# A change to a kernel

A Trainium2 kernel in raw Bass. Each change is traced through the code before it is run; then its result is given, and at the end why.

## The inputs

From the reference program:

~~~python
D_MODEL = 1024
BATCH = 1
SEQ = 256
DEPTH = 2
HEAD_DIM = 64
A_HEADS = 4
IDX_HEADS = 8
IDX_DIM = 64
DSA_TOPK_MAX = 256
DSA_IDX_SCALE = (IDX_HEADS ** -0.5) * (IDX_DIM ** -0.5)
B_HEADS = 4
MOBA_BLOCK = 256
MOBA_TOPK = 3
MOBA_Q_CHUNK = 64
C_HEADS = 8
Q_BLOCK = 128
D_FF = 2816
ROPE_THETA = 10000.0
RMS_EPS = 1e-6
A_WIDTH = A_HEADS * HEAD_DIM
B_WIDTH = B_HEADS * HEAD_DIM
C_WIDTH = C_HEADS * HEAD_DIM
MIX_WIDTH = A_WIDTH + B_WIDTH + C_WIDTH
IN_SIZES = (A_WIDTH, HEAD_DIM, HEAD_DIM, IDX_HEADS * IDX_DIM, IDX_DIM, IDX_HEADS,
            B_WIDTH, B_WIDTH, B_WIDTH,
            C_WIDTH, C_WIDTH, C_WIDTH, C_HEADS, C_WIDTH)
IN_WIDTH = sum(IN_SIZES)
POOL_WIDTH = 512
POOL_WINDOWS = (2, 4, 8, 16)
POOL_GROUPS = len(POOL_WINDOWS)
POOL_GROUP_DIM = POOL_WIDTH // POOL_GROUPS
GLA_HEADS = 4
GLA_DK = 64
GLA_DV = 128
GLA_KEY_WIDTH = GLA_HEADS * GLA_DK
GLA_VAL_WIDTH = GLA_HEADS * GLA_DV
GLA_GATE_RANK = 16
GLA_GATE_TAU = 16.0
GLA_CHUNK = 64
MLA_HEADS = 8
def setup_inputs(seed=0):
    out = dict(first_inputs(seed))
    for name, value in second_inputs(seed + 1).items():
        if name != "x":
            out[name + "_2"] = value
    return out
def setup_inputs(seed=0):
    import zlib
    import numpy as np
    out = dict(_drawn_inputs(seed))
    spreads = {}
    factors = {'a_q_norm': 3.562,
     'a_k_norm': 3.149,
     'b_q_norm': 3.802,
     'b_k_norm': 4.117,
     'c_q_norm': 3.568,
     'c_k_norm': 3.326,
     'norm_post_mix_2': 2.733,
     'norm_post_ffn_2': 3.663,
     'pool_scale_2': 3.296,
     'gla_norm_2': 5.078,
     'mla_q_norm_2': 8.0,
     'mla_kv_norm_2': 8.0}
    for name, (base, spread) in spreads.items():
        noise = np.random.default_rng([zlib.crc32(name.encode()), seed]).standard_normal(out[name].shape)
        drawn = base * np.exp(spread * noise) if base else spread * noise
        out[name] = __import__('jax').numpy.asarray(drawn.astype(out[name].dtype))
    for name, factor in factors.items():
        out[name] = (out[name] * factor).astype(out[name].dtype)
    return out
~~~

## The kernel

This version passes the check below. Parts that the changes do not touch are left out, as marked.

~~~python
from contextlib import ExitStack
import math
import numpy as np
import concourse.bass as bass
from concourse import mybir
F32 = mybir.dt.float32
F32R = mybir.dt.float32r
BF16 = mybir.dt.bfloat16
I32 = mybir.dt.int32
U32 = mybir.dt.uint32
ALU = mybir.AluOpType
ACT = mybir.ActivationFunctionType
AX_X = mybir.AxisListType.X
P = 128
SEQ, D, DEPTH = 256, 1024, 2
TT = SEQ // P
KC = D // P
F = 2816
STEPS = F // 256
EPS = 1e-6
NEG = -1e30
RING = 3
STATS_FFN, STATS_MIX, POST_ROW = 6, 0, 6
PART = 2048
# ... lines 25 to 29 left out
C_Q, I_Q, A_Q, A_K, A_V, I_K, I_W, C_F, C_K, C_V, B_Q, B_K, C_G, B_V = (
    sum(n for _, _, n in MIX1[:i]) for i in range(len(MIX1)))
# ... lines 32 to 65 left out
    for g, (name, c, n, kc) in enumerate(groups):
# ... lines 67 to 107 left out
GAIN_OF = [("ffn1_norm", 0), ("mix_norm", 0), ("ffn2_norm", 0), ("ffn1_norm", 1), ("mix_norm", 1), ("ffn2_norm", 1),
           ("norm_pre_mix_2", 0), ("norm_pre_ffn_2", 0), ("norm_pre_mix_2", 1), ("norm_pre_ffn_2", 1),
           ("norm_post_mix_2", 0), ("norm_post_ffn_2", 0), ("norm_post_mix_2", 1), ("norm_post_ffn_2", 1)]
POST_GAIN = {6: 10, 7: 11, 8: 12, 9: 13}
# ... lines 112 to 121 stand in the diff
def program_parts():
    parts, stages = [], []
    for l in range(DEPTH):
        for tag in ("f1", "mix", "f2"):
            stages.append((tag, l, len(parts)))
            if tag == "mix":
                parts += [("w_in", l, k * P, kc, c, n) for c, n, k, kc in WIN1]
                parts += [("w_out", l, k * P, kc, c, n) for c, n, k, kc in WOUT1]
            else:
                f = "ffn1" if tag == "f1" else "ffn2"
                parts += ffn_parts(f + "_w_gate", 0, f + "_w_up", 0, f + "_w_down", l)
    for l in range(DEPTH):
        stages.append(("mix2", l, len(parts)))
# ... lines 135 to 145 stand in the diff
H_BEFORE = [KC * r - 3 * sum(t == "mix2" for t, _, _ in STAGES[:r]) + 3 * sum(t == "ff2" for t, _, _ in STAGES[:r]) for r in range(len(STAGES))]
CHUNKWISE = [s > 0 and STAGES[s - 1][0] in ("mix2", "ff2") for s in range(len(STAGES))]
CHUNKS = [sum({"mix": 7, "mix2": 6}.get(t, 4) for t, _, _ in STAGES[:s]) for s in range(len(STAGES))]
SQUARES = [KC + KC * s + KC * POSTS_BEFORE[s] for s in range(len(STAGES))]
# ... lines 150 to 155 left out
def build(nc, w, out):
    with ExitStack() as ctx:
# ... lines 158 to 162 left out
        hid_hl = nc.alloc_sbuf_tensor_at("hid_hl", [P, FF, 2, SEQ], F32R, offset=arena_at)
# ... lines 164 to 167 left out
        w_hi = sb("w_hi", [P, RING, PART], F32R)
        w_lo = sb("w_lo", [P, RING, PART], F32R)
        h = sb("h", [P, KC, SEQ])
        x_hl = sb("x_hl", [P, KC, 2, SEQ], F32R)
        rows = sb("rows", [P, TT, D])
# ... lines 173 to 181 left out
        gains = sb("gains", [P, 14, KC])
        small1 = sb("small1", [P, DEPTH, SMALL1_W])
        small2 = sb("small2", [P, SMALL2_W])
        ps = ctx.enter_context(nc.psum_tensor("ps", [P, 8, 512], F32))
# ... lines 186 to 189 left out
        ident = cst("ident")
# ... lines 191 to 195 left out
        def sem(name):
            return ctx.enter_context(nc.semaphore(name))
        raw_in = [sem(f"raw_in{i}") for i in range(RING)]
        high_ready, low_ready, part_used = sem("high_ready"), sem("low_ready"), sem("part_used")
        const_in, tables_in, gains_in, setup_done = sem("const_in"), sem("tables_in"), sem("gains_in"), sem("setup_done")
        gains_scaled = sem("gains_scaled")
        x_in = [sem(f"x_in{i}") for i in range(4)]
        pad_set, first_hi, first_lo = sem("pad_set"), sem("first_hi"), sem("first_lo")
        first_in, second_in = [sem(f"first_in{i}") for i in range(3)], sem("second_in")
        small1_in, small2_in, pos_in = sem("small1_in"), sem("small2_in"), sem("pos_in")
        ang_set, sin_set, dve_step, pool_step = sem("ang_set"), sem("sin_set"), sem("dve_step"), sem("pool_step")
        chunk_done, h_ready, xhi_ready, xlo_ready = sem("chunk_done"), sem("h_ready"), sem("xhi_ready"), sem("xlo_ready")
        sq_ready, acc_ready, sum_done, mean_ready = sem("sq_ready"), sem("acc_ready"), sem("sum_done"), sem("mean_ready")
        root_ready, bcast_done = sem("root_ready"), sem("bcast_done")
        gained_ready, sets_clear = sem("gained_ready"), sem("sets_clear")
# ... lines 211 to 216 stand in the diff
            "proj_ready", "normed", "rope_ready", "cqk_ready", "qkT_done", "qkT_ready",
            "idx_done", "relu_ready", "idx_used", "mask_ready", "absz_ready", "ln_ready", "logf_ready",
            "cum_done", "aug_ready", "scores_done", "max_ready", "exp_ready", "pT_done", "pT_ready", "o_done",
# ... lines 220 to 227 left out
        def view(buf, i):
            _, _, _, kc, _, n = PARTS[i]
            return buf[:, i % RING, 0:kc * n].rearrange("p (k n) -> p k n", k=kc)
# ... lines 231 to 233 left out
        def piece_hi(act, i, q):
            a, n = piece(i, q)
            last = q == (3, 1)[i]
            act.wait_ge(raw_in[i] if last else (first_in[q], second_in)[i], 16)
            nc.scalar.copy(w_hi[:, i, a:a + n], raw[:, i, a:a + n]).then_inc(high_ready if last else first_hi, 1)
        def piece_lo(dve, i, q):
            a, n = piece(i, q)
            last = q == (3, 1)[i]
            dve.wait_ge(high_ready if last else first_hi, i + 1 if last else 3 * i + q + 1)
            nc.vector.tensor_tensor(w_lo[:, i, a:a + n], raw[:, i, a:a + n], w_hi[:, i, a:a + n].bitcast(F32),
                                    ALU.subtract).then_inc(low_ready if last else first_lo, 1)
        def split_hi(act, i):
            if i >= NP_:
                return
            act.wait_ge(raw_in[i % RING], 16 * (i // RING + 1))
            if i >= RING:
                act.wait_ge(part_used, i - RING + 1)
            nc.scalar.copy(w_hi[:, i % RING, 0:n_of(i)], raw[:, i % RING, 0:n_of(i)]).then_inc(high_ready, 1)
        def split_lo(dve, i):
            if i >= NP_:
                return
            dve.wait_ge(high_ready, i + 1)
            s, n = i % RING, n_of(i)
            nc.vector.tensor_tensor(w_lo[:, s, 0:n], raw[:, s, 0:n], w_hi[:, s, 0:n].bitcast(F32),
                                    ALU.subtract).then_inc(low_ready, 1)
        def wait_chunk(engine, s, c):
            tag, _, i0 = STAGES[s]
            if tag == "mix":
                if c == KC - 1:
                    engine.wait_ge(part_used, i0 + 19)
                else:
                    engine.wait_ge(chunk_done, CHUNKS[s] + c + 1)
            elif tag == "mix2":
                if c % 4 == 3:
                    engine.wait_ge(part_used, i0 + len(MIX2) + 2 + c // 4 + 1)
                else:
                    engine.wait_ge(chunk_done, CHUNKS[s] + 3 * (c // 4) + c % 4 + 1)
            elif c % 2:
                engine.wait_ge(part_used, i0 + 2 * STEPS + 3 * (c // 2) + 3)
            else:
                engine.wait_ge(chunk_done, CHUNKS[s] + c // 2 + 1)
        def pair_banks(p):
# ... lines 276 to 281 stand in the diff
            return x_hl[:, c, 0, :]
        def x_lo(c):
            return x_hl[:, c, 1, :]
        def region(a, shape):
            n = int(np.prod(shape))
            v = arena[:, a:a + n]
            if len(shape) == 2:
                v = v.rearrange("p (a b) -> p a b", a=shape[0])
            elif len(shape) == 3:
                v = v.rearrange("p (a b c) -> p a b c", a=shape[0], b=shape[1])
            return v
# ... lines 293 to 298 stand in the diff
        p1, pT1 = region(10656, (4, SEQ)), region(11680, (2, 512))
        log_f = region(10656, (TT, P))
        qkT = region(12704, (20, SEQ))
        rope_a, rope_b = region(17824, (576,)), region(17824 + 576, (576,))
        q_aug = ([proj[:, x // 2, C_Q + SEQ * (x % 2):C_Q + SEQ * (x % 2) + SEQ] for x in range(4)] +
                 [proj[:, x // 2, I_Q + SEQ * (x % 2):I_Q + SEQ * (x % 2) + SEQ] for x in range(1, 4)] + [rows[:, 0, 0:SEQ]])
# ... lines 305 to 324 left out
        eps_ms, rstd, post = stat[:, 2:4], stat[:, 4:6], stat[:, 6:8]
        group_ss, group_rs = stat[:, 8:44], stat[:, 44:80]
# ... lines 327 to 350 left out
        def batches1():
# ... lines 352 to 355 left out
            for name, qb, kb, vc, h0, gate, shared in (("c", 12, 16, C_V, 0, True, False), ("c", 12, 16, C_V, 4, True, False),
                                                       ("a", 0, 2, A_V, 0, False, True), ("b", 8, 10, B_V, 0, False, False)):
                for qt in range(TT):
                    nk = (qt + 1) * P
                    mix0 = {"a": 0, "b": 256, "c": 512}[name] + 64 * h0
                    out_.append(dict(
                        kind=name, qt=qt, nk=nk, scale=1.0, p=p1, pT=pT1,
# ... lines 363 to 368 left out
        def batches2():
            out_ = []
            for h0 in (0, 4):
                for qt in range(TT):
                    nk = (qt + 1) * P
                    out_.append(dict(
                        kind="m", qt=qt, nk=nk, scale=96 ** -0.5, p=p2, pT=pT2,
# ... lines 376 to 384 left out
        IDX_BANK, IDX_LAST = (2, 3, 0, 2, 3, 0, 3, 2), (None, None, None, 0, 1, 2, 4, 3)
        IDX_UNITS = [(qt, [par + 4 * half, par + 4 * half + 2]) for qt in range(TT) for half in range(2) for par in range(2)]
        @block.sync
        def _(sp):
            for q in range(4):
                sp.dma_start(h[:, 2 * q:2 * q + 2, :], w["x_t"][:, 2 * q:2 * q + 2, :]).then_inc(x_in[q], 16)
                a, n = piece(0, q)
                sp.dma_start(raw[:, 0, a:a + n], w["parts"][0, :, a:a + n]).then_inc(raw_in[0] if q == 3 else first_in[q], 16)
            for q in range(2):
                a, n = piece(1, q)
                sp.dma_start(raw[:, 1, a:a + n], w["parts"][1, :, a:a + n]).then_inc((second_in, raw_in[1])[q], 16)
            for i in range(2, NP_):
                if i >= RING:
                    sp.wait_ge(low_ready, i - RING + 1)
                sp.dma_start(raw[:, i % RING, 0:n_of(i)], w["parts"][i, :, 0:n_of(i)]).then_inc(raw_in[i % RING], 16)
                for tag, l, i0 in STAGES:
# ... lines 401 to 410 stand in the diff
            return nc.tensor.matmul(out_, a_lo, b_hi, start=False, stop=stop, skip_group_check=True)
        def matmul_pair(bank, w_h, w_l, hl, start, stop):
            nc.tensor.matmul(ps[:, bank, :], w_h, hl.rearrange("p x n -> p (x n)"), start=start, stop=False, skip_group_check=True)
            return nc.tensor.matmul(ps[:, bank, 0:SEQ], w_l, hl[:, 0, :], start=False, stop=stop, skip_group_check=True)
        def matmul_run(bank, kc, w_h, w_l, hl, start, stop):
            for c in range(kc):
                nc.tensor.matmul(ps[:, bank, :], w_h(c), hl(c).rearrange("p x n -> p (x n)"), start=start and c == 0, stop=False, skip_group_check=True)
            for c in range(kc):
# ... lines 419 to 421 left out
        def _(pe):
            due = Due()
            def part_ready(i):
                pe.wait_ge(low_ready, i + 1)
            def warm_up(n, bank=1):
                for _ in range(n):
                    nc.tensor.matmul(ps[:, bank, :], unsel[:, 0, 0:P], unsel[:, :, :].rearrange("p a b -> p (a b)"), start=True, stop=True,
                                     skip_group_check=True)
# ... lines 430 to 435 left out
            def closing_sum(bank, s):
# ... lines 437 to 440 left out
                warm_up(1)
# ... lines 442 to 446 left out
            def to_rows(bank, col):
                for t in range(TT):
# ... lines 449 to 454 stand in the diff
                h0 = due("hidlo_ready", STEPS) - STEPS
                stats_at = 1 if i0 and not CHUNKWISE[s] else 2
                if CHUNKWISE[s]:
                    part_ready(i0 + 1)
                    for c in range(KC):
                        pe.wait_ge(xlo_ready, x0 + c + 1)
                        for p in range(2):
                            hi, lo = view(w_hi, i0 + p), view(w_lo, i0 + p)
# ... lines 463 to 465 left out
                            if c == KC - 1:
                                m.then_inc(part_used, 1)
                for p in range(2 * CHUNKWISE[s], 2 * STEPS):
# ... lines 469 to 471 left out
                    if p >= 3:
                        pe.wait_ge(up_free, u0 + p - 2)
                    hi, lo = view(w_hi, i), view(w_lo, i)
# ... lines 475 to 477 left out
                    else:
                        order = []
                        for f in range(2):
                            if p == stats_at and f == 1:
                                pe.wait_ge(const_in, 16)
                                stats_sum(STATS_FFN)
# ... lines 484 to 489 stand in the diff
                        if i == 0 and c % 2 == 0 and f == 0:
                            pe.wait_ge(*((first_lo, c // 2 + 1) if c < 6 else (low_ready, 1)))
                        if i == 1 and c % 4 == 0 and f == 0:
                            pe.wait_ge(*((first_lo, 4) if c == 0 else (low_ready, 2)))
                        if p == 0 and f == 0:
                            pe.wait_ge(xlo_ready, x0 + c + 1)
# ... lines 496 to 501 stand in the diff
                    for n, (k0, kc) in enumerate(DOWN):
                        i = i0 + 2 * STEPS + 3 * q + n
                        part_ready(i)
                        hi, lo = view(w_hi, i), view(w_lo, i)
                        for c in range(2):
                            if q == 0 and c == 0:
                                pe.wait_ge(hidlo_ready, h0 + (k0 + kc) // 2)
# ... lines 509 to 512 left out
                            else:
                                m = matmul_run(down_bank(2 * q + c), kc, lambda k: hi[:, k, c * P:(c + 1) * P], lambda k: lo[:, k, c * P:(c + 1) * P],
                                               lambda k: hid_hl[:, k0 + k, :, :], k0 == 0, n == 2)
                            if n == 2 and c == 0:
                                m.then_inc(chunk_done, 1)
                        m.then_inc(part_used, 1)
                if post_norm:
                    closing_sum(STATS_FFN, s)
# ... lines 521 to 528 stand in the diff
                    for c in range(n):
                        m = nc.tensor.transpose(ps[:, bank + (c if singly else c // 2), (c % 2) * SEQ + t * P:(c % 2) * SEQ + (t + 1) * P],
                                                src[:, t, o + c * P:o + (c + 1) * P], ident)
# ... lines 532 to 537 left out
            def project_by_chunk(i, banks, chunks, o, opens, closes, ready):
                part_ready(i)
                n = PARTS[i][5]
                hi, lo = view(w_hi, i), view(w_lo, i)
# ... lines 542 to 547 left out
                m.then_inc(part_used, 1)
            def project(i, banks, chunks, o=0, opens=True, closes=True, free=None, ready=None, x=whole_x, between=None):
# ... lines 550 to 553 left out
                hi, lo = view(w_hi, i), view(w_lo, i)
# ... lines 555 to 565 left out
                m.then_inc(part_used, 1)
# ... lines 567 to 575 left out
            def project_out(i0, parts, m, ready=None, read=None, held={}, stops={}, x=parts_of(m_hl), singly=False):
                i = i0 + m
                c0, n_all, k0, kc = parts[m]
                part_ready(i)
                hi, lo = view(w_hi, i), view(w_lo, i)
                last = m == 3 or parts is WO2 and m == 2
                for n in range(n_all // P):
# ... lines 583 to 589 left out
                    for k in range(kc):
# ... lines 591 to 598 left out
                        mm = nc.tensor.matmul(mixer_out(c), hs[1], m_hi, start=False, stop=last and k == kc - 1, skip_group_check=True)
                    if last and n < n_all // P - 1:
                        mm.then_inc(chunk_done, 1)
                mm.then_inc(part_used, 1)
# ... lines 603 to 638 left out
            def mixer1(s, i0):
# ... lines 640 to 651 left out
                def index_scores(u):
# ... lines 653 to 656 left out
                    for x, hd in enumerate(hds):
                        r = slice(64 * (hd % 2), 64 * (hd % 2) + 64)
                        mm = nc.tensor.matmul(ps[:, IDX_BANK[u], x * SEQ:x * SEQ + nk], qkT[r, 3 + hd // 2, qt * P:(qt + 1) * P],
                                              qkT[r, 7, 0:nk], start=True, stop=True, skip_group_check=True)
                    mm.then_inc(S["idx_done"], 1)
# ... lines 662 to 756 left out
            def mixer2(s, l, i0):
# ... lines 758 to 947 left out
                pe.wait_ge(root_ready, due("root_ready"))
# ... lines 949 to 964 left out
        def _(act):
            due = Due()
            def next_x(s, c, wait=True):
                if wait:
                    act.wait_ge(h_ready, due("h_ready"))
                nc.scalar.activation(x_hi(c), h[:, c, :], ACT.Copy, scale=gains[:, s, c:c + 1]).then_inc(xhi_ready, 1)
            def square(src, c):
                nc.scalar.activation(squares[:, c, :], src, ACT.Square).then_inc(sq_ready, 1)
            def post_gain(s, c, src):
                nc.scalar.activation(gained[:, c, :], src, ACT.Copy, scale=gains[:, POST_GAIN[s], c:c + 1]).then_inc(gained_ready, 1)
            def turned_hi(mdue, n, gain, dst, o=0, bank=0, singly=False):
                for c in range(n):
                    if c % 2 == 0:
                        act.wait_ge(S["turn_done"], mdue("turn_done"))
                    m = nc.scalar.activation(dst[:, o + c, 0, :], ps[:, bank + (c if singly else c // 2), (c % 2) * SEQ:(c % 2 + 1) * SEQ], ACT.Copy,
# ... lines 980 to 988 stand in the diff
                    square(h[:, c, :], c)
                    square(h[:, c + 1, :], c + 1)
            def ffn(s, i0, post_norm):
                due("root_ready")
                for p in range(2 * STEPS):
                    early = s == 0 or CHUNKWISE[s]
                    if not (early and p in (1, 2)):
                        split_hi(act, i0 + p + 3)
# ... lines 997 to 1002 left out
                    else:
                        act.wait_ge(hid_ready, due("hid_ready"))
                        nc.scalar.copy(hid_hl[:, p - 1:p + 1, 0, :], u_tmp.rearrange("p (f n) -> p f n", f=2)).then_inc(hidhi_ready, 1)
                    if s == 0 and p == 2:
                        act.dma_start(pos_i[:, :], w["pos"]).then_inc(pos_in, 16)
                        act.dma_start(const[:, SETUP_W:], w["const"][:, SETUP_W:]).then_inc(tables_in, 16)
                        act.dma_start(small1[:, :, :], w["small1"]).then_inc(small1_in, 16)
                        act.dma_start(small2[:, :], w["small2"][0]).then_inc(small2_in, 16)
                    if s == 0 and p == 6:
# ... lines 1012 to 1021 stand in the diff
                    for c in (2 * q, 2 * q + 1):
                        if post_norm and q == KC // 2 - 1:
                            wait_chunk(act, s, c)
                            square(ps[:, down_bank(c), 0:SEQ], c)
                        elif post_norm:
                            act.wait_ge(h_ready, due("h_ready"))
# ... lines 1028 to 1047 left out
            def batch_weights(batches, i):
# ... lines 1049 to 1052 left out
                for k in range(4):
                    x = slot_of(k)
                    nc.scalar.activation(b["p"][:, x, 0:b["nk"]], score_bank(k, b["nk"]), ACT.Exp, bias=neg_max(i)[:, x:x + 1],
                                         scale=b["scale"], accum_out=row_sum(i)[:, k:k + 1]).then_inc(S["exp_ready"], 1)
            def batch_turned(batches, i):
                act.wait_ge(S["pT_done"], pT_before[i] + 2)
                nc.scalar.copy(batches[i]["pT"][:, 1, :], ps[:, 3, :]).then_inc(S["pT2_ready"], 1)
            def evacuate(i0, m):
# ... lines 1061 to 1063 left out
                act.wait_ge(part_used, i0 + m + 1)
                if g == 0:
                    act.wait_ge(root_ready, due("root_ready"))
# ... lines 1067 to 1069 left out
            def mixer1(s, l, i0):
# ... lines 1071 to 1075 left out
                def group_squares(c0, n):
                    sq = ffn_tmp[:, 0:2 * n].rearrange("p (t n) -> p t n", t=TT)
                    for t in range(TT):
                        nc.scalar.activation(sq[:, t, :], proj[:, t, c0:c0 + n], ACT.Square).then_inc(S["gsq_ready"], 1)
# ... lines 1080 to 1124 left out
                def after_part(m):
                    last = groups_of(WIN1)[m][1]
# ... lines 1127 to 1167 left out
                    if m == 13:
                        act.wait_ge(S["proj_ready"], 7)
                        for t in range(TT):
                            gate = proj[:, t, C_G:C_G + 512]
                            nc.scalar.activation(gate, gate, ACT.Sigmoid).then_inc(S["gate_ready"], 1)
# ... lines 1173 to 1188 left out
            def mixer2(s, l, i0):
# ... lines 1190 to 1213 left out
                def evac_keys(m):
                    _, c0, _, _, _, g, _ = MIX2[m]
                    h0 = c0 // P
# ... lines 1217 to 1225 left out
                def row_squares(c0, n, seen, col):
                    act.wait_ge(S["proj_ready"], seen)
                    for t in range(TT):
                        nc.scalar.activation(ffn_tmp[:, t * n:(t + 1) * n], proj2[:, t, c0:c0 + n], ACT.Square,
                                             accum_out=group_ss[:, col + t:col + t + 1]).then_inc(S["gsq_ready"], 1)
                def copy_heads(u, bank):
# ... lines 1232 to 1234 left out
                    nc.scalar.copy(dst[0:96, x:x + 2, :].rearrange("p a b -> p (a b)"), ps[0:96, bank, :]).then_inc(S["headT_ready"], 1)
                def within_part(m):
                    if m == 4:
                        act.wait_ge(S["a1T_done"], 1)
                        nc.scalar.copy(a1T[0:16, :], ps[0:16, 2, 0:SEQ]).then_inc(S["a1T_ready"], 1)
# ... lines 1240 to 1246 left out
                    if m == 13:
                        act.wait_ge(S["go_done"], 2)
                        for par in (1, 0):
                            if par == 0:
                                act.wait_ge(S["go_used"], 2)
                            nc.scalar.activation(ffn_tmp[:, 512 * par:512 * par + 512], ps[:, 2 + par, :], ACT.Square).then_inc(S["gosq_ready"], 1)
# ... lines 1253 to 1259 left out
                def after_part(m):
# ... lines 1261 to 1268 left out
                    if m == 10:
                        for x, dst in enumerate((q_decT, k_invT)):
                            act.wait_ge(S["gT_done"], x + 1)
                            nc.scalar.copy(dst.rearrange("p a b -> p (a b)"), ps[:, x, :]).then_inc(S["gT_ready"], 1)
# ... lines 1273 to 1302 left out
                    if m == 21:
                        for x in range(2):
                            act.wait_ge(S["poolT_done"], x + 1)
                            nc.scalar.copy(pdT[:, 2 * x:2 * x + 2, :].rearrange("p a b -> p (a b)"), ps[:, 2 + x, :]).then_inc(S["poolT_ready"], 1)
# ... lines 1307 to 1332 left out
            act.dma_start(gains[:, :, :].rearrange("p a b -> p (a b)"), w["gains"]).then_inc(gains_in, 16)
# ... lines 1334 to 1359 left out
        def _(dve):
            due = Due()
            chain = [0]
            def step(ins):
                chain[0] += 1
                ins.then_inc(dve_step, 1)
                dve.wait_ge(dve_step, chain[0])
            def inverse_root(mdue, dst, sums_, n):
                nc.vector.tensor_scalar(dst, sums_, 1 / n, EPS, ALU.mult, ALU.add).then_inc(S["gmean"], 1)
# ... lines 1369 to 1382 left out
            def token_roots(bank):
                dve.wait_ge(sum_done, due("sum_done"))
                step(nc.vector.tensor_scalar(eps_ms, ps[:, bank, 0:TT], EPS / D, EPS * EPS, ALU.mult, ALU.add))
                nc.vector.tensor_scalar(rstd, ps[:, bank, 0:TT], 1 / D, EPS, ALU.mult, ALU.add).then_inc(mean_ready, 1)
# ... lines 1387 to 1389 left out
            def post_norm(s, bank, scaled, part, after, added=0):
                for c in range(added, KC - 1):
                    if c == 3:
                        split_lo(dve, part)
# ... lines 1394 to 1396 left out
                if scaled:
                    nc.vector.scalar_tensor_tensor(post, ps[:, bank, 0:TT], 1 / D, eps_ms, ALU.mult, ALU.add).then_inc(mean_ready, 1)
                else:
# ... lines 1400 to 1406 stand in the diff
                        dve.wait_ge(gained_ready, due("gained_ready"))
                    g = gained[:, c:c + n, :]
                    nc.vector.tensor_tensor(g, g, row.unsqueeze(1).to_broadcast([P, n, SEQ]), ALU.mult).then_inc(dve_step, 1)
                    chain[0] += 1
                    return chain[0]
# ... lines 1412 to 1426 stand in the diff
                take(1, 1, at1)
                at = times_row(2, 2)
                next_x_lo(s + 1, 1)
                for c in range(2, KC, 2):
                    take(c, 2, at)
                    if c < KC - 2:
                        at = times_row(c + 2, 2)
# ... lines 1434 to 1438 left out
                for n in (4, 2):
                    step(nc.vector.tensor_tensor(squares[:, 0:n, :], squares[:, 0:n, :], squares[:, n:2 * n, :], ALU.add))
                nc.vector.tensor_tensor(acc, squares[:, 0, :], squares[:, 1, :], ALU.add).then_inc(acc_ready, 1)
            def turned_lo(mdue, n, gain, dst, o=0, bank=0, singly=False):
                for c in range(n):
                    if singly or c % 2 == 0:
                        dve.wait_ge(S["thi_ready"], mdue("thi_ready"))
                    m = nc.vector.scalar_tensor_tensor(dst[:, o + c, 1, :], ps[:, bank + (c if singly else c // 2), (c % 2) * SEQ:(c % 2 + 1) * SEQ],
# ... lines 1447 to 1452 stand in the diff
                    b = pair_banks(p)
                    taken = STEPS * FFN_BEFORE[s] + p // 2
                    if taken and p % 2 == 0:
                        dve.wait_ge(hid_ready, taken)
                    elif taken:
                        dve.wait_ge(hidlo_ready, taken)
                    return nc.vector.tensor_reduce(dst.rearrange("p (f n) -> p f n", f=2), ps[:, b:b + 2, :].rearrange("p b (x n) -> p b n x", x=2),
                                                   AX_X, ALU.add).then_inc(up_free, 1)
                def scaled_gate(j):
                    dve.wait_ge(up_free, 2 * STEPS * FFN_BEFORE[s] + 2 * j + 1)
                    g2 = g_tmp.rearrange("p (f n) -> p f n", f=2)
                    nc.vector.tensor_tensor(g2, g2, row_b.unsqueeze(1).to_broadcast([P, 2, SEQ]), ALU.mult).then_inc(scaled_ready, 1)
                def hidden(j):
                    dve.wait_ge(up_free, 2 * STEPS * FFN_BEFORE[s] + 2 * j + 2)
                    dve.wait_ge(silu_ready, due("silu_ready"))
                    nc.vector.tensor_tensor(u_tmp, g_tmp, u_tmp, ALU.mult).then_inc(hid_ready, 1)
                def hidden_lo(j):
                    dve.wait_ge(hidhi_ready, due("hidhi_ready"))
                    nc.vector.tensor_tensor(hid_hl[:, 2 * j:2 * j + 2, 1, :], u_tmp.rearrange("p (f n) -> p f n", f=2),
                                            hid_hl[:, 2 * j:2 * j + 2, 0, :].bitcast(F32), ALU.subtract).then_inc(hidlo_ready, 1)
# ... lines 1473 to 1494 left out
                for j in range(1, STEPS):
# ... lines 1496 to 1501 left out
                    split_lo(dve, i0 + 2 * j + 4)
# ... lines 1503 to 1505 left out
                        in_half_turns(j - 5)
                    if s == 0 and j in (7, 8):
                        narrowed(j - 7)
# ... lines 1509 to 1514 stand in the diff
                        add_square(KC - 3, KC - 2)
                        split_lo(dve, i0 + 2 * STEPS + 3 * q + 3)
                        split_lo(dve, i0 + 2 * STEPS + 3 * q + 4)
                        break
                    split_lo(dve, i0 + 2 * STEPS + 3 * q + 3)
                    if q < KC // 2 - 1:
                        split_lo(dve, i0 + 2 * STEPS + 3 * q + 4)
                    for c in (2 * q, 2 * q + 1):
# ... lines 1523 to 1526 left out
                        if post_norm_:
                            m.then_inc(h_ready, 1)
# ... lines 1529 to 1533 left out
                        nc.vector.tensor_tensor(h[:, c, :], h[:, c, :], t, ALU.add).then_inc(h_ready, 1)
# ... lines 1535 to 1551 left out
            def batch_maxima(batches, i):
# ... lines 1553 to 1560 left out
                nc.vector.tensor_scalar(mx, mx, -b["scale"], None, ALU.mult).then_inc(S["max_ready"], 1)
# ... lines 1562 to 1564 left out
            def batch_values(batches, i):
# ... lines 1566 to 1569 left out
                nc.vector.tensor_tensor(b["out"].rearrange("p (a b) -> p a b", a=4), ps[:, 2, 0:256].rearrange("p (a b) -> p a b", a=4),
                                        r_inv.unsqueeze(2).to_broadcast([P, 4, 64]), ALU.mult).then_inc(S["o_ready"], 1)
            def mixer1(s, l, i0):
# ... lines 1573 to 1578 left out
                def head_means(heads_):
# ... lines 1580 to 1582 left out
                    nc.vector.tensor_scalar(group_rs[:, 0:n], group_ss[:, 0:n], 1 / 64, EPS, ALU.mult, ALU.add).then_inc(S["gmean"], 1)
# ... lines 1584 to 1596 left out
                def add_index(u):
# ... lines 1598 to 1600 left out
                    for x, hd in enumerate(hds):
                        base_ = negmask[:, SEQ - nk:SEQ] if (u % 4, x) == (0, 0) else score[:, qt, 0:nk]
                        ins = nc.vector.scalar_tensor_tensor(score[:, qt, 0:nk], relu_r[:, u % 2, x, 0:nk], w_idx[:, qt, hd:hd + 1],
# ... lines 1604 to 1626 left out
                def within_part(m):
# ... lines 1628 to 1640 left out
                    if m == 14:
                        for t in range(TT):
# ... lines 1643 to 1645 left out
                            nc.vector.tensor_tensor(c, c, proj[:, t, C_G:C_G + 512], ALU.mult).then_inc(S["gated"], 1)
                    top_rounds({10: 4, 11: 4, 13: 2}.get(m, 0))
                def after_part(m):
                    if m in (1, 7):
                        head_means(8)
                    if m == 5:
# ... lines 1652 to 1656 left out
                        nc.vector.scalar_tensor_tensor(z_abs, z_f, -1.0, z_f, ALU.mult, ALU.max).then_inc(S["absz_ready"], 1)
# ... lines 1658 to 1673 left out
                    if m == 6:
# ... lines 1675 to 1677 left out
                        nc.vector.tensor_scalar(log_f[:, :, 32:40], log_f[:, :, 0:8], -1.0, None, ALU.mult).then_inc(S["logf_ready"], 1)
# ... lines 1679 to 1713 left out
            def mixer2(s, l, i0):
# ... lines 1715 to 1782 left out
                def branch(n):
# ... lines 1784 to 1786 left out
                    gate = gates[:, :, g * D + 512 * m:g * D + 512 * (m + 1)]
# ... lines 1788 to 1898 left out
        def _(pool):
            due = Due()
            chain = [0]
            def step(ins):
                chain[0] += 1
                ins.then_inc(pool_step, 1)
                pool.wait_ge(pool_step, chain[0])
# ... lines 1906 to 1915 left out
            def token_roots(v):
                pool.wait_ge(mean_ready, due("mean_ready"))
                nc.gpsimd.tensor_tensor(v, v, cst("minus_half").to_broadcast([P, v.shape[1]]), ALU.pow).then_inc(root_ready, 1)
# ... lines 1919 to 1927 left out
            for s, (tag, l, i0) in enumerate(STAGES):
                token_roots(rstd)
                if s and STAGES[s - 1][0] in ("mix", "mix2"):
                    pool.wait_ge(hidlo_ready, STEPS * FFN_BEFORE[s] + 3)
# ... lines 1932 to 1964 left out
                if tag == "mix2":
# ... lines 1966 to 1976 left out
                    for t in range(TT):
                        q = qf[:, t, :].rearrange("p (h n) -> p h n", n=96)[:, :, 64:96].rearrange("p h (x n) -> p h x n", x=2)
# ... lines 1979 to 1985 stand in the diff
        return a.reshape(KC, P).T
    a = {k: np.asarray(v) for k, v in inputs.items()}
    a["w_in"] = a["w_in"][:, :, MIX1_FROM]
    a["w_in_2"] = a["w_in_2"][:, :, MIX2_FROM]
    parts = np.zeros((NP_, P, PART), np.float32)
    for i, (name, l, r0, kc, c0, n) in enumerate(PARTS):
        t = a[name][l, r0:r0 + kc * P, c0:c0 + n]
        parts[i, :, 0:kc * n] = t.reshape(kc, P, n).transpose(1, 0, 2).reshape(P, kc * n)
    small1 = np.zeros((P, DEPTH, SMALL1_W), np.float32)
    small2 = np.zeros((DEPTH, P, SMALL2_W), np.float32)
    for l in range(DEPTH):
        for g, name in enumerate(("a_q_norm", "a_k_norm", "b_q_norm", "b_k_norm", "c_q_norm", "c_k_norm")):
            small1[:, l, 64 * g:64 * g + 64] = a[name][l]
        small1[:, l, 384:392] = a["forget_bias"][l]
        small1[:, l, 392:394] = np.stack([np.tile(a[n][l], 2) for n in ("c_q_norm", "c_k_norm")], 1)
        small2[l, :, 0:256] = a["b_gla_a_2"][l]
        small2[l, 0:16, 256:512] = a["w_gla_a2_2"][l]
        small2[l, :, 512:1024] = a["w_pool_2"][l].transpose(1, 0, 2).reshape(P, 512)
        small2[l, :, 1024:1028] = a["pool_scale_2"][l].reshape(4, P).T
        small2[l, :, 1028:1032] = a["gla_norm_2"][l].reshape(4, P).T
# ... lines 2006 to 2012 stand in the diff
    from concourse.bass_utils import run_bass_kernel_spmd
    nc = bacc.Bacc("TRN2", target_bir_lowering=False, num_devices=1)
    arrays, aps = {}, {}
    for name, v in lay_out(inputs).items():
# ... lines 2017 to 2023 stand in the diff
~~~

## The check

Each version is built for the chip and then run in the instruction-level simulator with its race detector on. The run must end, and the outputs must be finite and agree with the reference within bounds. A version can fail by a data race, a semaphore race, a deadlock, NaN or inf, wrong values, a read of memory that it has not written, or a refusal by the build. The simulator fills memory that was never written with NaN and refuses most reads of bytes that still belong to an earlier tile.

## Change 1, to the kernel above

~~~diff
--- before.py
+++ after.py
@@ -112,10 +112,13 @@
 SMALL1_W, SMALL2_W = 394, 1037
 FF = F // P
 DOWN = ((0, 8), (8, 6), (14, 8))
-def ffn_parts(gate, gate0, up, up0, down, l):
+DOWN_ROWS = ((0, 4), (4, 4), (8, 4), (12, 4), (16, 4), (20, 2))
+def ffn_parts(gate, gate0, up, up0, down, l, by_rows=False):
     out = []
     for j in range(STEPS):
         out += [(gate, l, 0, KC, gate0 + 256 * j, 256), (up, l, 0, KC, up0 + 256 * j, 256)]
+    if by_rows:
+        return out + [(down, l, k * P, kc, 512 * m, 512) for m in range(2) for k, kc in DOWN_ROWS]
     for q in range(KC // 2):
         out += [(down, l, k * P, kc, 256 * q, 256) for k, kc in DOWN]
     return out
@@ -135,11 +138,12 @@
         parts += [(name, l, k * P, kc, c, n) for name, c, n, k, kc, _, _ in MIX2]
         parts += [("w_o_2", l, k * P, kc, c, n) for c, n, k, kc in WO2]
         stages.append(("ff2", l, len(parts)))
-        parts += ffn_parts("w_ffn_gu_2", 0, "w_ffn_gu_2", F, "w_ffn_down_2", l)
+        parts += ffn_parts("w_ffn_gu_2", 0, "w_ffn_gu_2", F, "w_ffn_down_2", l, l == DEPTH - 1)
     return parts, stages
 PARTS, STAGES = program_parts()
 NP_ = len(PARTS)
 MIXERS = ("mix", "mix2")
+LAST = len(STAGES) - 1
 FFN_BEFORE = [sum(t not in MIXERS for t, _, _ in STAGES[:s]) for s in range(len(STAGES))]
 MIXERS_BEFORE = [s - FFN_BEFORE[s] for s in range(len(STAGES))]
 POSTS_BEFORE = [sum(t in ("mix2", "ff2") for t, _, _ in STAGES[:r]) for r in range(len(STAGES))]
@@ -211,6 +215,8 @@
         up_free, scaled_ready, silu_ready, hid_ready = sem("up_free"), sem("scaled_ready"), sem("silu_ready"), sem("hid_ready")
         hidhi_ready, hidlo_ready = sem("hidhi_ready"), sem("hidlo_ready")
         out_ready, out_done = sem("out_ready"), sem("out_done")
+        hrows_done, hrows_ready, last_gain_in = sem("hrows_done"), sem("hrows_ready"), sem("last_gain_in")
+        token_done, outsq_ready = sem("token_done"), sem("outsq_ready")
         pT_before = [0, 1, 3, 4, 6, 7, 9, 10, 12]
         S = {n: sem(n) for n in (
             "post_mean", "post_root", "turn_done", "thi_ready", "tlo_ready", "rows_ready", "gmean", "groot",
@@ -276,6 +282,8 @@
             return 2 * (p % 3)
         def down_bank(c):
             return (6, 0, 4, 2)[c // 2] + c % 2
+        def down_row_bank(m, t):
+            return (6, 2)[m] + t
         def mixer_out(c):
             return ps[:, 4 + c % 4, (c // 4) * SEQ:(c // 4 + 1) * SEQ]
         def x_hi(c):
@@ -293,6 +301,8 @@
         acc, row_b = region(18464, (SEQ,)), region(18720, (SEQ,))
         gained = region(11264, (KC, SEQ))
         squares = rows.rearrange("p t (c n) -> p (t c) n", n=SEQ)
+        squared_rows = region(15776, (2, TT, 512))
+        h_rows, out_rows, last_gain = rows, region(13728, (TT, D)), region(11264, (D,))
         proj = region(0, (TT, IN1))
         qk_a, qk_b, qk_i = region(7584, (TT, 384)), region(8352, (TT, 512)), region(9376, (TT, 640))
         score, work = region(9376, (TT, SEQ)), region(9888, (TT, SEQ))
@@ -401,10 +411,13 @@
                     if tag == "ff2" and l < DEPTH - 1 and i == i0 + 8:
                         sp.wait_ge(part_used, i0 + 1)
                         sp.dma_start(small2[:, :], w["small2"][l + 1]).then_inc(small2_in, 16)
-            for q in range(KC // 2):
-                sp.wait_ge(out_ready, q + 1)
-                sp.dma_start(out[:, 2 * q:2 * q + 2, :], h[:, 2 * q:2 * q + 2, :]).then_inc(out_done, 16)
-            sp.wait_ge(out_done, 16 * (KC // 2))
+                    if tag == "ff2" and l == DEPTH - 1 and i == i0 + 8:
+                        sp.wait_ge(part_used, i0 + 1)
+                        sp.dma_start(last_gain, w["last_gain"]).then_inc(last_gain_in, 16)
+            for n in range(4):
+                sp.wait_ge(out_ready, n + 1)
+                sp.dma_start(out[:, n // 2, 512 * (n % 2):512 * (n % 2) + 512], out_rows[:, n // 2, 512 * (n % 2):512 * (n % 2) + 512]).then_inc(out_done, 16)
+            sp.wait_ge(out_done, 16 * 4)
         def matmul3(out_, a_hi, a_lo, b_hi, b_lo, start, stop):
             nc.tensor.matmul(out_, a_hi, b_hi, start=start, stop=False, skip_group_check=True)
             nc.tensor.matmul(out_, a_hi, b_lo, start=False, stop=False, skip_group_check=True)
@@ -449,6 +462,37 @@
                     m = nc.tensor.matmul(ps[:, bank, SEQ + t * P:SEQ + (t + 1) * P], col[:, t:t + 1].to_broadcast([P, P]), ident,
                                          start=True, stop=True, skip_group_check=True)
                 m.then_inc(bcast_done, 1)
+            def turn_h(n):
+                if n:
+                    pe.wait_ge(hrows_ready, n)
+                for c in range(4):
+                    m = nc.tensor.transpose(ps[:, 7, c * P:(c + 1) * P], h[:, 4 * (n % 2) + c, (n // 2) * P:(n // 2 + 1) * P], ident)
+                m.then_inc(hrows_done, 1)
+            def down_rows(i0, h0):
+                k_parts = [(m, n) for m in range(2) for n in range(len(DOWN_ROWS))]
+                def products(x, t):
+                    m, n = k_parts[x]
+                    k0, kc = DOWN_ROWS[n]
+                    i = i0 + 2 * STEPS + x
+                    hi, lo = view(w_hi, i), view(w_lo, i)
+                    for k in range(kc):
+                        a = (hid_hl[:, k0 + k, v, t * P:(t + 1) * P] for v in range(2))
+                        mm = matmul3(ps[:, down_row_bank(m, t), :], *a, hi[:, k, :], lo[:, k, :], k0 + k == 0, k0 + k == FF - 1)
+                    return mm
+                pe.wait_ge(hrows_ready, 4)
+                for x in range(len(k_parts) - 2):
+                    part_ready(i0 + 2 * STEPS + x)
+                    if x < len(DOWN_ROWS):
+                        pe.wait_ge(hidlo_ready, h0 + sum(DOWN_ROWS[x]) // 2)
+                    if x == len(DOWN_ROWS):
+                        pe.wait_ge(up_free, due("up_free", 0))
+                    products(x, 0)
+                    products(x, 1).then_inc(part_used, 1)
+                part_ready(i0 + 2 * STEPS + len(k_parts) - 1)
+                for t in range(TT):
+                    for x in (len(k_parts) - 2, len(k_parts) - 1):
+                        mm = products(x, t)
+                    mm.then_inc(token_done, 1)
             def ffn(s, i0, post_norm):
                 x0 = due("xlo_ready", KC) - KC
                 u0 = due("up_free", 2 * STEPS) - 2 * STEPS
@@ -484,6 +528,8 @@
                             if p == stats_at + 1 and f == 1:
                                 pe.wait_ge(root_ready, due("root_ready"))
                                 to_rows(STATS_FFN, rstd)
+                            if s == LAST and f == 1 and p in (6, 8, 10, 12):
+                                turn_h(p // 2 - 3)
                             m = matmul_run(pair_banks(p) + f, KC, lambda c: hi[:, c, f * P:(f + 1) * P], lambda c: lo[:, c, f * P:(f + 1) * P],
                                            lambda c: x_hl[:, c, :, :], True, True)
                     for c, f in order:
@@ -496,6 +542,9 @@
                         m = matmul_pair(pair_banks(p) + f, hi[:, c, f * P:(f + 1) * P], lo[:, c, f * P:(f + 1) * P],
                                         x_hl[:, c, :, :], c == 0, c == KC - 1)
                     m.then_inc(part_used, 1)
+                if s == LAST:
+                    down_rows(i0, h0)
+                    return
                 for q in range(KC // 2):
                     if q == 1:
                         pe.wait_ge(up_free, u0 + 2 * STEPS)
@@ -521,8 +570,7 @@
                     warm_up(5)
                     pe.wait_ge(root_ready, due("root_ready"))
                     to_rows(POST_ROW, post)
-                    if s + 1 < len(STAGES):
-                        warm_up(10)
+                    warm_up(10)
             def turn(ready, n, src, o=0, bank=0, singly=False):
                 for t in range(TT):
                     pe.wait_ge(*ready[t])
@@ -980,9 +1028,10 @@
                                              scale=gain[:, c:c + 1])
                     if singly or c % 2 == 1 or c == n - 1:
                         m.then_inc(S["thi_ready"], 1)
+            def row_square(m, t):
+                nc.scalar.activation(squared_rows[:, m, t, :], ps[:, down_row_bank(m, t), :], ACT.Square,
+                                     accum_out=group_ss[:, 2 * m + t:2 * m + t + 1]).then_inc(outsq_ready, 1)
             def after_post(s):
-                if s + 1 == len(STAGES):
-                    return
                 for c in range(0, KC, 2):
                     next_x(s + 1, c)
                     next_x(s + 1, c + 1, c == 0)
@@ -1012,10 +1061,24 @@
                         act.wait_ge(const_in, 16)
                         nc.scalar.activation(neg_ident[:, :], ident, ACT.Copy, scale=NEG).then_inc(setup_done, 1)
                         nc.scalar.copy(later_bf[:, :], cst("later")).then_inc(setup_done, 1)
+                    if s == LAST and p in (7, 9, 11, 13):
+                        n = (p - 7) // 2
+                        act.wait_ge(hrows_done, n + 1)
+                        nc.scalar.copy(h_rows[:, n // 2, 512 * (n % 2):512 * (n % 2) + 512], ps[:, 7, :]).then_inc(hrows_ready, 1)
                     if s == 0 and p == 2 * STEPS - 2:
                         act.wait_ge(ang_set, 1)
                         for x in range(2):
                             nc.scalar.activation(rope2[:, x], rope2_ang[:, x], ACT.Sin).then_inc(sin_set, 1)
+                if s == LAST:
+                    for x in range(2 * len(DOWN_ROWS) - 3):
+                        split_hi(act, i0 + 2 * STEPS + x + 3)
+                        if x == len(DOWN_ROWS) - 1:
+                            for t in range(TT):
+                                row_square(0, t)
+                    for t in range(TT):
+                        act.wait_ge(token_done, t + 1)
+                        row_square(1, t)
+                    return
                 for q in range(KC // 2):
                     split_hi(act, i0 + 2 * STEPS + 3 * q + 3)
                     split_hi(act, i0 + 2 * STEPS + 3 * q + 4)
@@ -1400,7 +1463,6 @@
                     nc.vector.tensor_scalar(post, ps[:, bank, 0:TT], 1 / D, EPS, ALU.mult, ALU.add).then_inc(mean_ready, 1)
                 due("root_ready")
                 row = ps[:, POST_ROW, SEQ:2 * SEQ]
-                last = s + 1 == len(STAGES)
                 dve.wait_ge(bcast_done, due("bcast_done"))
                 def times_row(c, n):
                     for _ in range(n):
@@ -1412,15 +1474,7 @@
                 def take(c, n, scaled_at):
                     dve.wait_ge(dve_step, scaled_at)
                     nc.vector.tensor_tensor(h[:, c:c + n, :], h[:, c:c + n, :], gained[:, c:c + n, :],
-                                            ALU.add).then_inc(out_ready if last else h_ready, 1)
-                if last:
-                    at = times_row(0, 2)
-                    for c in range(2, KC, 2):
-                        then = times_row(c, 2)
-                        take(c - 2, 2, at)
-                        at = then
-                    take(KC - 2, 2, at)
-                    return
+                                            ALU.add).then_inc(h_ready, 1)
                 take(0, 1, times_row(0, 1))
                 at1 = times_row(1, 1)
                 next_x_lo(s + 1, 0)
@@ -1447,6 +1501,31 @@
                                                        gain[:, c:c + 1], dst[:, o + c, 0, :].bitcast(F32), ALU.mult, ALU.subtract)
                     if singly or c % 2 == 1 or c == n - 1:
                         m.then_inc(S["tlo_ready"], 1)
+            def last_rows(i0):
+                def gain_rows(m, t):
+                    a = 512 * m
+                    return nc.vector.tensor_tensor(out_rows[:, t, a:a + 512], ps[:, down_row_bank(m, t), :], last_gain[:, a:a + 512], ALU.mult)
+                for x in range(2 * len(DOWN_ROWS) - 3):
+                    split_lo(dve, i0 + 2 * STEPS + x + 3)
+                    if x == len(DOWN_ROWS) - 1:
+                        dve.wait_ge(part_used, i0 + 2 * STEPS + len(DOWN_ROWS))
+                        dve.wait_ge(last_gain_in, 16)
+                        for t in range(TT):
+                            gain_rows(0, t)
+                        for t in range(TT):
+                            dve.wait_ge(outsq_ready, t + 1)
+                            step(nc.vector.scalar_tensor_tensor(eps_ms[:, t:t + 1], group_ss[:, t:t + 1], 1 / D, eps_ms[:, t:t + 1], ALU.mult, ALU.add))
+                for t in range(TT):
+                    dve.wait_ge(token_done, t + 1)
+                    step(gain_rows(1, t))
+                    dve.wait_ge(outsq_ready, TT + t + 1)
+                    nc.vector.scalar_tensor_tensor(post[:, t:t + 1], group_ss[:, 2 + t:3 + t], 1 / D, eps_ms[:, t:t + 1], ALU.mult,
+                                                   ALU.add).then_inc(mean_ready, 1)
+                    dve.wait_ge(root_ready, due("root_ready"))
+                    for m in range(2):
+                        r = out_rows[:, t, 512 * m:512 * m + 512]
+                        nc.vector.scalar_tensor_tensor(r, r, post[:, t:t + 1], h_rows[:, t, 512 * m:512 * m + 512], ALU.mult,
+                                                       ALU.add).then_inc(out_ready, 1)
             def ffn(s, i0, post_norm_):
                 def both(dst, p):
                     dve.wait_ge(part_used, i0 + p + 1)
@@ -1509,6 +1588,9 @@
                     if s == 0 and j == 9:
                         query_gains()
                 hidden_lo(STEPS - 1)
+                if s == LAST:
+                    last_rows(i0)
+                    return
                 for q in range(KC // 2):
                     if post_norm_ and q == KC // 2 - 1:
                         add_square(KC - 4, KC - 2)
@@ -1979,7 +2061,10 @@
                         rotate(q, 8, 16, rope2[:, 1, t, :], rope2[:, 0, t, :], q, rope_c, rope_d)
                     nc.gpsimd.memset(pool_pad[:, :], 0.0).then_inc(S["rope_ready"], 1)
                     group_roots(mdue, group_rs[:, 4:12])
-                if tag in ("mix2", "ff2"):
+                if s == LAST:
+                    for t in range(TT):
+                        token_roots(post[:, t:t + 1])
+                elif tag in ("mix2", "ff2"):
                     token_roots(post)
 def lay_out(inputs):
     def of_features(a):
@@ -2006,7 +2091,8 @@
         small2[l, :, 1032:1035] = a["mla_q_norm_2"][l].reshape(3, P).T
         small2[l, :, 1035:1037] = a["mla_kv_norm_2"][l].reshape(2, P).T
     gains = np.stack([of_features(a[name][l]) for name, l in GAIN_OF], 1).reshape(P, -1)
-    return {"parts": parts, "x_t": a["x"][0].T.reshape(KC, P, SEQ).transpose(1, 0, 2), "gains": gains, "small1": small1,
+    last_gain = np.broadcast_to(a["norm_post_ffn_2"][DEPTH - 1], (P, D))
+    return {"last_gain": last_gain, "parts": parts, "x_t": a["x"][0].T.reshape(KC, P, SEQ).transpose(1, 0, 2), "gains": gains, "small1": small1,
             "small2": small2, "pos": a["positions_2"][0].reshape(TT, P).T, "const": np.concatenate(list(CONST.values()), 1)}
 def kernel(**inputs):
     import concourse.bacc as bacc
@@ -2017,7 +2103,7 @@
         v = np.ascontiguousarray(v)
         arrays[f"in_{name}"] = v
         aps[name] = nc.dram_tensor(f"in_{name}", v.shape, mybir.dt.from_np(v.dtype), kind="ExternalInput").ap()
-    out = nc.dram_tensor("out_h", (P, KC, SEQ), F32, kind="ExternalOutput").ap()
+    out = nc.dram_tensor("out_h", (P, TT, D), F32, kind="ExternalOutput").ap()
     build(nc, aps, out)
     r = run_bass_kernel_spmd(nc, [arrays], core_ids=[0])
-    return np.ascontiguousarray(r.results[0]["out_h"].transpose(1, 0, 2).reshape(D, SEQ).T)[None]
+    return np.ascontiguousarray(r.results[0]["out_h"].transpose(1, 0, 2).reshape(SEQ, D))[None]
~~~

### Trace

**Step 1. The hunks in order.**
- `DOWN_ROWS`, `by_rows`: the last FFN gets 12 down parts of up to 4×512 = 2048 = `PART`, the same count as 4×3 before.
- `LAST` = 9, stage `ff2`, l = 1.
- New semaphores: `hrows_done`, `hrows_ready`, `last_gain_in`, `token_done`, `outsq_ready`.
- `down_row_bank`: m=0 gives banks 6, 7; m=1 gives banks 2, 3.
- Regions: `squared_rows` 15776..17823, `out_rows` 13728..15775, `last_gain` 11264..12287; `h_rows` is `rows`.
- SP: load of `last_gain`; four stores from `out_rows`.
- PE: `turn_h` transposes `h` into bank 7; `down_rows` accumulates; `ffn` returns early for `LAST`; `warm_up(10)` unconditional.
- ACT: `row_square` reads the down banks, writes `squared_rows` and `group_ss`; copies bank 7 to `h_rows`; new `LAST` loop.
- DVE: `last` branch of `post_norm` removed; `last_rows` added.
- Pool: two `token_roots(post[:, t:t + 1])`.
- Host: `last_gain` input, output shape (P, TT, D).

**Step 2. Parts and the ring.** Write B = i0 + 22. Down parts are B..B+11. ACT splits x = 0..8, parts B+3..B+11; DVE does the same. `split_hi` of B+x+3 waits `part_used >= B+x+1`. The largest wait is B+9 at x = 8. PE increments `part_used` for x = 0..9, reaching B+10, so every wait is met. Parts B+10 and B+11 sit in different ring slots and are both covered by `part_ready(B+11)`. No part follows, so the missing increments hurt nobody.

**Step 3. `turn_h` and bank 7.** PE transposes at p = 6, 8, 10, 12 (n = 0..3), and for n ≥ 1 waits `hrows_ready >= n`, raised by the ACT copy itself. ACT at p = 7, 9, 11, 13 waits `hrows_done >= n+1`. Is there a cycle? ACT at p = 7 has waited on `part_used >= i0+8` inside `split_hi`, which PE gives after part 7 without needing `hrows_ready`. PE at p = 8 then receives `hrows_ready` 1. The pattern repeats to p = 13 with no loop in the waits. `pair_banks` uses banks 0..5 and the statistics use bank 6, so bank 7 is free during the gate and up steps. The earlier readers of bank 7, and some of those of `squares` (which aliases `rows`), are in lines left out.

**Step 4. PE reuse of banks.** `down_rows` waits `hrows_ready >= 4` before writing bank 7. Banks 2, 3 are first written at x = 6, after `up_free >= due("up_free", 0)`; p = 19 is their last pair user (19 % 3 = 1). The body of `Due` is left out. The `hidlo_ready` waits are h0+2, 4, 6, 8, 10, 11, matching k0+kc = 4..22 halved. `start` is true only at k0+k = 0 and each output fills one 512-column bank. Accumulation is sound.

**Step 5. First `row_square`: is the bank finished?** ACT reaches `row_square(0, t)` at x = 5, after `split_hi(act, B+8)`, which executes `act.wait_ge(part_used, B+6)`. That count is raised by `products(5, 1)`, the last matmul of m=0. The Trainium skill, "TensorE: Matmul & The Clock Gate", states that matmuls complete in program order, so banks 6 and 7 are both complete. The read after PE's write is ordered by that wait.

**Step 6. ACT and DVE on banks 6, 7.** DVE at x = 5:
- `split_lo(dve, B+8)` waits `high_ready >= B+9`;
- `dve.wait_ge(part_used, B+6)`, `dve.wait_ge(last_gain_in, 16)`;
- `gain_rows(0, 0)` reads `ps[:, 6, :]`, `gain_rows(0, 1)` reads `ps[:, 7, :]`;
- only afterwards `dve.wait_ge(outsq_ready, t + 1)`.

ACT at x = 5: the `split_hi` copy raises `high_ready` to B+9, then `row_square(0, 0)` reads `ps[:, 6, :]` and `row_square(0, 1)` reads `ps[:, 7, :]`.

Does any wait separate the two readers? `high_ready` orders DVE after the copy, not after the squares that follow it. `outsq_ready` is waited on after both `gain_rows`. ACT waits on nothing from DVE here. So ACT reads and DVE reads of banks 6 and 7, all 128 partitions, are unordered. The Trainium skill, "PSUM — Partial Sum Buffer", states that a ScalarE read and a VectorE read of the same bank and quadrant collide and return wrong data. This is a PSUM bank conflict, on bank 6 first.

**Step 7. The same pair on banks 2, 3.** At the tail ACT runs `act.wait_ge(token_done, t + 1)` then `row_square(1, t)` on bank 2+t. DVE runs `dve.wait_ge(token_done, t + 1)` then `step(gain_rows(1, t))` on bank 2+t, and waits `outsq_ready >= TT + t + 1` only after it. Both engines are released by the same increment and read the whole bank together. This second conflict is the tighter in time. PE meanwhile writes bank 3 while t = 0 readers use bank 2, which are distinct.

**Step 8. SBUF regions.** `hid_hl` as [22, 2, 256] holds 11264 elements; if its offset is the arena start, the new regions begin just past it, and none overlaps another or `acc` and `row_b` at 18464. `last_gain` overlays `gained`, last read by DVE in stage 8's `take`; the DMA waits `part_used >= i0+1`, and that part needed `xlo_ready` for all 8 chunks, which follow `h_ready`. The places of `g_tmp` and `u_tmp` are left out.

**Step 9. Statistics chain.** `group_ss[:, 0:4]` is written through `accum_out` and read after `outsq_ready` 1..4. `eps_ms` updates go through `step`. `post` passes `mean_ready` to Pool and returns by `root_ready`. The removed `due("root_ready")` in `post_norm` is replaced by two in `last_rows`, matching two Pool roots. `out_rows[:, t, 0:512]` from `gain_rows(0, t)` is followed by stepped DVE instructions before its final read. `h_rows` is ordered through `hrows_ready` 4, PE, `token_done`. `out_ready` counts 1..4 in the order SP stores: n // 2 = t, n % 2 = m.

**Step 10. Weighing.** Counts, ring waits and values close; no deadlock appears. Two places leave ACT and DVE reading one PSUM bank with no ordering on any schedule: banks 6, 7 after part B+5, then banks 2, 3 after `token_done`. The first met is `row_square(0, 0)` against `gain_rows(0, 0)` on bank 6. The forecast is a data race in the form of a PSUM bank conflict.

Verdict before the run: it fails with a data race (chance of passing: 17 in 100).

### Result

The version failed with a data race.

~~~text
PsumBankConflict: PSUM bank conflict (core 0): DVE READ(ps) and the earlier Activation READ(ps) both use PSUM bank 6, partitions 0-31, and nothing orders them: the earlier instruction is Activation instruction #1091 and engine DVE is only synchronized with Activation instructions through #1090.
Prior Instruction I-14400 : ACT Activation out=[dt.float32@arena_set+15776:[[18976, 128], [1, 512]], dt.float32@stat_set+8:[[212, 128], [1, 1]]] in=[dt.float32@ps_set+3072:[[4096, 128], [1, 512]], 0, 1, 0] func=ActivationFunctionType.Square  update:S[outsq_ready]++1
Current Instruction I-17501 : DVE TensorTensor wait:S[last_gain_in]>=16 out=[dt.float32@arena_set+13728:[[18976, 128], [1, 512]]] in=[dt.float32@ps_set+3072:[[4096, 128], [1, 512]], dt.float32@arena_set+11264:[[18976, 128], [1, 512]]] op=AluOpType.mult 
~~~

## Trying a fix

Step 6 found this fault: instruction #1091, updating `outsq_ready`, is `row_square(0, 0)`; I-17501 is `gain_rows(0, 0)` on bank 6, with DVE synchronized only through #1090. Step 7 names the same slip on banks 2 and 3. Both need the `outsq_ready` wait before the DVE read.

~~~diff
--- before.py
+++ after.py
@@ -1512,12 +1512,11 @@
                         dve.wait_ge(last_gain_in, 16)
                         for t in range(TT):
+                            dve.wait_ge(outsq_ready, t + 1)
                             gain_rows(0, t)
-                        for t in range(TT):
-                            dve.wait_ge(outsq_ready, t + 1)
                             step(nc.vector.scalar_tensor_tensor(eps_ms[:, t:t + 1], group_ss[:, t:t + 1], 1 / D, eps_ms[:, t:t + 1], ALU.mult, ALU.add))
                 for t in range(TT):
                     dve.wait_ge(token_done, t + 1)
+                    dve.wait_ge(outsq_ready, TT + t + 1)
                     step(gain_rows(1, t))
-                    dve.wait_ge(outsq_ready, TT + t + 1)
                     nc.vector.scalar_tensor_tensor(post[:, t:t + 1], group_ss[:, 2 + t:3 + t], 1 / D, eps_ms[:, t:t + 1], ALU.mult,
                                                    ALU.add).then_inc(mean_ready, 1)
~~~

Counts 1 to 4 of `outsq_ready` now order each square before the DVE read of its bank. ACT's squares wait on `part_used` or `token_done`, never on these DVE reads, so no cycle arises. Merging the first two loops keeps each step of `eps_ms`. The remaining risk is a fault hidden behind the first stop, chiefly an overlap of the new regions with buffers placed in left-out lines. A pass is likely. Chance of passing: 83 in 100.

The patched version passed the check.

The pass confirms the ordering on bank 6 and the absence of a cycle; the second move of a wait, for banks 2 and 3, was not tested alone, and the patched version was not run on a chip. The patch cures the fault. "never on these DVE reads" holds only of direct waits: `token_done` follows `low_ready` counts that DVE raises after `gain_rows(0, t)`. No cycle results.

## Why change 1 failed

The deciding rule is in the message and in the Trainium skill, "PSUM — Partial Sum Buffer": two engines may not access one bank and quadrant at once, reads against reads included. Before the change, ACT's branch for the earlier chunks began with a wait on DVE's `h_ready`; the lines after that wait are left out.

A run on a chip is harmed when the reads overlap: that page gives a collision error and mostly wrong data. On bank 6 DVE's 2048-element `split_lo` may hide the overlap; on banks 2 and 3 one `token_done` increment releases both readers (not run).

The trace in hindsight. One sentence of step 9 is false: the diff does not remove `due("root_ready")` from `post_norm`, where it stands as an unchanged line; the last stage likely skips it because DVE's `ffn` returns after `last_rows(i0)`, though the call of `post_norm` stands in left-out lines. The count of two in `last_rows` still matches Pool's two roots. Step 6 decided the case, and the message confirms its pair and bank. Step 7's second conflict, on banks 2 and 3, appears in no run, but the patched version removes it by the same reordering.

Step 3 (earlier readers of bank 7 and some of those of `squares`), step 4 (`Due`) and step 8 (arena offset, places of `g_tmp` and `u_tmp`) rested on left-out lines. The patched version leaves those accesses unchanged and passes, which settles these doubts for the simulator only.

To carry over. When a change lets two engines access one PSUM bank and quadrant, reads included, a shared wait on a third engine's semaphore is not enough: check that some chain of waits starts one access only after the other has completed.
